# A change to a kernel

A Trainium2 kernel in raw Bass. Each change is traced through the code before it is run; then its result is given, and at the end why.

## The inputs

From the reference program:

~~~python
D_MODEL = 1024
BATCH = 1
SEQ = 1024
DEPTH = 1
DEC_BATCH = 8
DEC_SEQ = 8
PAST_LEN = 1024
PAGE_SIZE = 128
HEAD_DIM = 64
NSA_HEADS = 8
NSA_KV_HEADS = 2
NSA_GROUP = NSA_HEADS // NSA_KV_HEADS
NSA_W = NSA_HEADS * HEAD_DIM
NSA_KV_W = NSA_KV_HEADS * HEAD_DIM
CMP_LEN = 32
CMP_STRIDE = 16
CMP_HID = 128
SLC_BLOCK = 64
SLC_TOPK = 16
WINDOW = 512
RET_HEADS = 4
RET_W = RET_HEADS * HEAD_DIM
RET_CHUNK = 64
MEM_HEADS = 4
MEM_W = MEM_HEADS * HEAD_DIM
N_MEM = 256
MIX_W = NSA_W + RET_W + MEM_W
IN_SIZES = (NSA_W, 2 * NSA_KV_W, 2 * NSA_KV_W, 2 * NSA_KV_W, 3 * NSA_HEADS, NSA_W, RET_W, RET_W, RET_W, RET_W, MEM_W, MEM_W)
IN_W = 2 * NSA_W + 6 * NSA_KV_W + 3 * NSA_HEADS + 4 * RET_W + 2 * MEM_W
Q_BLOCK = 128
ROPE_BASE = 10000.0
EPS = 1e-6
NEG_INF = -1e30
SCALE = HEAD_DIM ** -0.5
kernel_name = 'hymba_nsa_retention_decoder_step'
_drawn_inputs = setup_inputs
def setup_inputs(seed: int = 0) -> dict:
    key = jax.random.key(seed)
    ks = jax.random.split(key, 24)
    f32 = jnp.float32
    nrm = lambda k, s, sc: jax.random.normal(k, s, f32) * sc
    n_pages = PAST_LEN // PAGE_SIZE
    n_used = DEC_BATCH * n_pages
    n_pool = n_used + n_used // 4
    wb = min(WINDOW, PAST_LEN)
    page_table = jax.random.permutation(ks[8], n_pool)[:n_used].reshape(DEC_BATCH, n_pages).astype(jnp.int32)
    return {
        'x_prompt': nrm(ks[0], (BATCH, SEQ, D_MODEL), 1.0),
        'mem_prompt': nrm(ks[1], (BATCH, N_MEM, D_MODEL), 1.0),
        'x_sample': nrm(ks[2], (DEC_BATCH, DEC_SEQ, D_MODEL), 1.0),
        'cache_nsa_cmp': nrm(ks[3], (DEPTH, n_pool, PAGE_SIZE, 2, NSA_KV_HEADS, HEAD_DIM), 1.0),
        'cache_nsa_slc': nrm(ks[4], (DEPTH, n_pool, PAGE_SIZE, 2, NSA_KV_HEADS, HEAD_DIM), 1.0),
        'cache_nsa_win': nrm(ks[5], (DEPTH, DEC_BATCH, wb, 2, NSA_KV_HEADS, HEAD_DIM), 1.0),
        'state_ret': nrm(ks[6], (DEPTH, DEC_BATCH, RET_HEADS, HEAD_DIM, HEAD_DIM), 1.0),
        'cache_mem': nrm(ks[7], (DEPTH, DEC_BATCH, N_MEM, 2, MEM_HEADS, HEAD_DIM), 1.0),
        'page_table': page_table,
        'ln_mix': 1.0 + nrm(ks[9], (DEPTH, D_MODEL), 0.05),
        'w_in': nrm(ks[10], (DEPTH, D_MODEL, IN_W), D_MODEL ** -0.5),
        'cmp_pe': nrm(ks[11], (DEPTH, 2, CMP_LEN, HEAD_DIM), 0.1),
        'cmp_w1': nrm(ks[12], (DEPTH, 2, CMP_LEN * HEAD_DIM, CMP_HID), (CMP_LEN * HEAD_DIM) ** -0.5),
        'cmp_b1': nrm(ks[13], (DEPTH, 2, CMP_HID), 0.02),
        'cmp_w2': nrm(ks[14], (DEPTH, 2, CMP_HID, HEAD_DIM), CMP_HID ** -0.5),
        'ret_gn': 1.0 + nrm(ks[15], (DEPTH, RET_W), 0.05),
        'ln_mem': 1.0 + nrm(ks[16], (DEPTH, D_MODEL), 0.05),
        'w_mem_kv': nrm(ks[17], (DEPTH, D_MODEL, 2 * MEM_W), D_MODEL ** -0.5),
        'w_out': nrm(ks[18], (DEPTH, MIX_W, D_MODEL), MIX_W ** -0.5),
        'ln_final': 1.0 + nrm(ks[19], (D_MODEL,), 0.05),
    }
def setup_inputs(seed=0):
    import zlib
    import numpy as np
    out = dict(_drawn_inputs(seed))
    spreads = {}
    factors = {'cache_nsa_cmp': 2.764,
     'cache_nsa_slc': 4.878,
     'cmp_pe': 5.637,
     'cmp_b1': 8.0,
     'ret_gn': 4.299,
     'cache_mem': 3.24}
    for name, (base, spread) in spreads.items():
        noise = np.random.default_rng([zlib.crc32(name.encode()), seed]).standard_normal(out[name].shape)
        drawn = base * np.exp(spread * noise) if base else spread * noise
        out[name] = jnp.asarray(drawn.astype(out[name].dtype))
    for name, factor in factors.items():
        out[name] = (out[name] * factor).astype(out[name].dtype)
    return out
~~~

## The kernel

This version passes the check below. Parts that the changes do not touch are left out, as marked.

~~~python
import numpy as np
import concourse.bass as bass
from concourse import mybir
F32 = mybir.dt.float32
F32R = mybir.dt.float32r
BF16 = mybir.dt.bfloat16
I32 = mybir.dt.int32
ALU = mybir.AluOpType
ACT = mybir.ActivationFunctionType
AX = mybir.AxisListType
D = 1024
T = 1024
NDB, DS = 8, 8
NS_TOK = NDB * DS
PAST, PAGE, NPOOL = 1024, 128, 80
NPG = PAST // PAGE
HD = 64
QT = T // 128
NT = QT + 1
NM = 256
WIN = 512
INW = 3352
# ... lines 23 to 26 left out
C_QN, C_KVC, C_KVS, C_KVW, C_G, C_ZN, C_QR, C_ZR, C_QM, C_ZM = 0, 512, 768, 1024, 1280, 1304, 1816, 2584, 2840, 3096
# ... lines 28 to 35 left out
def constants():
# ... lines 37 to 46 left out
    rb, rs = r // 64, r % 8
# ... lines 48 to 81 left out
        self.nc, self.at, self.tag = nc, at, tag
# ... lines 83 to 87 left out
class Link:
    def __init__(self, eng, sem):
        self.eng, self.sem, self.n = eng, sem, 0
    def do(self, ins):
        self.n += 1
        ins.then_inc(self.sem, 1)
    def wait(self):
        self.eng.wait_ge(self.sem, self.n)
    def step(self, ins):
        self.do(ins)
        self.wait()
def build(nc, io):
# ... lines 100 to 102 left out
    def S(name):
        if name not in sem:
            sem[name] = nc.alloc_semaphore(name)
        return sem[name]
    hD = nc.dram_tensor("h_scratch", [T + NS_TOK, INW], F32, kind="Internal").ap()
# ... lines 108 to 124 left out
    ident = fix("ident", [128, 128])
# ... lines 126 to 132 left out
    OC = fix("OC", [128, NT, 256])
# ... lines 134 to 139 left out
    HST = 4
# ... lines 141 to 146 left out
    z_at = ra.at
# ... lines 148 to 151 left out
    psum = nc.alloc_psum_tensor("psum", [128, 8 * 512], F32)
    bank = lambda b, n=512: psum[:, 512 * b:512 * b + n]
# ... lines 154 to 162 left out
    g_at = rc.at
# ... lines 164 to 195 left out
    rt = [rg(f"rt{i}", [128, 512]) for i in range(2)]
    assert rg.at <= g_end, (rg.at, g_end)
# ... lines 198 to 203 stand in the diff
    rp = Region(nc, arena, "p_")
    split_at = rp.at
    QA = [rp(f"QA{i}", [128, 12, 128], F32R) for i in range(2)]
    qb1_at = rp.at
    rp.at += 12 * 128 * 4
    QB = [rp("QB0", [128, 12, 128], F32R), nc.alloc_sbuf_tensor_at("p_QB1", [128, 12, 128], F32R, offset=qb1_at)]
    assert rp.at <= split_at + 2 * (4 * 4 * WMAX) + 2 * (KT * 4 * WMAX) and qb1_at + 12 * 128 * 4 >= split_at + 2 * (4 * 4 * WMAX) + KT * 4 * WMAX
# ... lines 211 to 220 stand in the diff
    PTs = [rp(f"PT{i}", [128, 512]) for i in range(NPT0)]
    assert rp.at >= z_at, (rp.at, z_at)
    qd1_at = rp.at
    qd1 = rp("qd1", [128, 12, 128])
# ... lines 225 to 230 left out
    rp.at += 2 * NEAR_W
    cmpb0 = rp("cmpb0", [128, 64], BF16)
    ks_at = rp.at
    KS = rp("KS", [128, 2, T], F32R)
    KW = rp("KW", [128, 2, NC + T + NC], F32R)
    v_at = rp.at
    V = rp("V", [128, 2, QT, 128])
    KM = rp("KM", [128, 4, NM], F32R)
    VM = rp("VM", [128, 2, 256])
    rk = Region(nc, rp.at, "pk_")
# ... lines 241 to 248 stand in the diff
    SG = ru("SG", [128, 2, NPG, 256])
    MK = nc.alloc_sbuf_tensor_at("s_MK", [128, 4, 2, 512], F32, offset=sg_at)
    wg_at = ru.at
    WG = ru("WG", [128, 2, 4, 256])
    ru.at = wg_at + 4 * 2 * 512 * 4
# ... lines 254 to 259 left out
    QP = ru("QP", [128, NDB, 64])
    QM = ru("QM", [128, 2, NDB, 32])
    PC = ru("PC", [128, 64])
    pw_at = ru.at
    PW = ru("PW", [128, WIN + 64])
# ... lines 265 to 269 left out
    PTS = ru("PTS", [128, 15, 128])
# ... lines 271 to 275 left out
    kvn = ru("kvn", [128, 512])
# ... lines 277 to 280 left out
    pp = ru("pp", [128, 64])
    sc = ru("sc", [128, 2, 14])
    sel = ru("sel", [128, 16])
    smx, snb, ssm, rs3 = ru("smx", [128, 10]), ru("snb", [128, 8]), ru("ssm", [128, 10]), ru("rs3", [128, 3])
    zs = ru("zs", [NS_TOK, D])
    pt = ru("pt", [1, NDB * NPG], I32)
    gs = ru("gs", [NS_TOK, 24])
# ... lines 288 to 293 stand in the diff
    dwhi = [rd(f"whi{i}", [128, KT, 512], F32R) for i in range(2)]
    dwlo = [rd(f"wlo{i}", [128, KT, 512], F32R) for i in range(2)]
    gf = rd("gf", [128, D])
    assert rd.at <= ident_at, (rd.at, ident_at)
    mt = [nc.alloc_sbuf_tensor_at(f"d_mt{i}", [128, D], F32, offset=at) for i, at in enumerate((qd0_at, qd1_at))]
    rd = Region(nc, split_at, "d_")
    dxh = [rd(f"xh{i}", [128, KT, 128], F32R) for i in range(2)]
    dxl = [rd(f"xl{i}", [128, KT, 128], F32R) for i in range(2)]
    xr = [rd(f"xr{i}", [128, D]) for i in range(2)]
    assert rd.at <= split_at + 4 * 12 * 128 * 4
    rd = Region(nc, ks_at, "d_")
# ... lines 305 to 316 stand in the diff
    FIRST, SECOND = by_first[0:2]
    TILES = [6, 1, 0, 7, 5, 2, 3, 4]
    par = {i: k % 2 for k, i in enumerate(TILES)}
    rank = {i: k // 2 for k, i in enumerate(TILES)}
# ... lines 321 to 328 stand in the diff
    D_ORDER = [QT] + sorted(range(QT), key=lambda i: of_tile[i][-1])
    NITEM = NDB // 2 + 1
# ... lines 331 to 334 left out
    MEM_CHUNKS = (6, 14)
# ... lines 336 to 340 left out
    def trunk():
        jobs, steps, late = [], [], []
# ... lines 343 to 394 left out
        for j in range(2, NCH):
            tiles = (NT, NT + 1) if j in MEM_CHUNKS else range(NT)
# ... lines 397 to 414 left out
    proj_jobs, b_steps = trunk()
# ... lines 416 to 424 left out
    last_job, first_job = {}, {}
    for q, (j, t) in enumerate(proj_jobs):
        last_job[j] = q
        first_job.setdefault(j, q)
    def wait_stored(eng, q):
        for i in range(HST):
            eng.wait_ge(S(f"h_out{i}"), 16 * len(range(i, q + 1, HST)))
# ... lines 432 to 452 left out
        at = (KT if CHUNKS[e[1]][0] else 0) + k
        return gcol[:, at:at + 1]
    def split_hi(act, e, halves):
        for half in halves:
# ... lines 457 to 462 left out
            raw, hi, _ = split_views(e, half)
# ... lines 464 to 468 left out
    def split_lo(dve, e, halves):
        for half in halves:
# ... lines 471 to 473 left out
            if e[0] == "w":
                for k in range(4):
                    dve.wait_ge(S("w_hi"), before + k + 1)
                    ins = nc.vector.scalar_tensor_tensor(out=lo[:, k], in0=raw[:, k], scalar=split_gain(e, 4 * half + k), in1=hi[:, k].bitcast(F32), op0=ALU.mult, op1=ALU.subtract)
# ... lines 478 to 494 left out
        ch, cl = tile_col(t) + (NS_TOK if t > QT else 0), tile_col(t) - (NS_TOK if t > QT else 0)
# ... lines 496 to 505 left out
        at = tile_col(n) + (NS_TOK if n > QT and dst is xhi or n == QT and dst is xlo else -NS_TOK if n > QT else 0)
        return (xhi if n == QT else dst)[:, 4 * g:4 * g + 4, at:at + tile_rows(n)]
    def sp_trunk(sp):
# ... lines 509 to 519 left out
        for what, n in b_steps:
# ... lines 521 to 542 left out
            elif what == "load_r":
                load_r(sp, n)
                if n == 2:
                    sp.wait_ge(S("r_zero"), 2)
                    for i in range(4):
                        pr, par = i // 2, i % 2
# ... lines 549 to 555 left out
            elif what == "r_s_out":
                sp.wait_ge(S("r_ns"), 4)
                for i in range(4):
                    pr, par = i // 2, i % 2
# ... lines 560 to 590 left out
        ch = Link(pool, S("r_pool"))
# ... lines 592 to 606 left out
        for what, n in b_steps:
# ... lines 608 to 756 left out
        for what, n in b_steps:
# ... lines 758 to 832 left out
        rows, other = slice(64 * kv, 64 * kv + 64), slice(64 - 64 * kv, 128 - 64 * kv)
        return KM[rows, kv::2, :], KM[other, kv::2, :], psum[rows, 2048:2560].rearrange("p (h m) -> p h m", h=2)
    def act_trunk(act):
# ... lines 836 to 845 left out
        for what, n in b_steps:
# ... lines 847 to 929 left out
            elif what == "ktr":
                act.wait_ge(S("p_ktr"), n + 1)
                for kv in range(2):
                    hv, _, src = k_views(n, kv)
                    nc.scalar.copy(hv, src).then_inc(S("p_khi"), 1)
    def dve_trunk(dve):
        ch = Link(dve, S("x_dve"))
# ... lines 937 to 957 left out
        for what, n in b_steps:
# ... lines 959 to 975 left out
            elif what == "ev" and proj_jobs[n][1] == QT:
# ... lines 977 to 980 left out
                dst, at = hst[n % HST][0:NS_TOK, 0:w_n[j]], 512 * (n % 4)
# ... lines 982 to 987 left out
            elif what == "ev" and not by_act(proj_jobs[n][0]):
# ... lines 989 to 992 left out
                dst = hst[n % HST][0:tile_rows(t), 0:w_n[j]]
                if turned(j, t):
                    _, tok = turned_parts(j, t)
# ... lines 996 to 999 left out
            elif what == "tr":
                dve.wait_ge(S("c_hi"), n + 1)
                if n < 8:
                    dst, src = pe_views(n, ctlo)
                    hv, _ = pe_views(n, cthi)
                    nc.vector.tensor_tensor(dst, src, hv.bitcast(F32), ALU.subtract).then_inc(S("c_pel"), 1)
                dst, src = ct_views(n, ctlo)
                hv, _ = ct_views(n, cthi)
# ... lines 1008 to 1106 left out
    class retention_dve:
# ... lines 1108 to 1168 left out
        def finish(self):
            dve, ch = self.dve, self.ch
            v, sd, rs = small[:, 80:116], small[:, 116:152], small[:, 116:152]
# ... lines 1172 to 1175 left out
            for n in range(NT):
# ... lines 1177 to 1179 left out
                nc.vector.tensor_tensor(oc, oc, rs[0:r, 4 * n:4 * n + 4].rearrange("p (h o) -> p h o", o=1).to_broadcast([r, 4, HD]), ALU.mult).then_inc(S("r_done"), 1)
    def rsqrt_polish(dve, ch, y, v, tmp, done=None):
# ... lines 1182 to 1189 left out
            dve.wait_ge(done, 1)
    SM = 28
    NPAIR = NDB // 2
# ... lines 1193 to 1200 stand in the diff
        if l >= 16:
            m = l - 16
            return [(at + j, 24 + 2 * m + j, 3, 2 * m + j, 0, NM, [(base + 512 * j, NM)], 256 * j) for j in range(2)]
        g, j = l // 4, l % 2
        h, k0 = g + 4 * j, 0 if l % 4 < 2 else max(0, i - WIN // 128)
        n = 128 * (i + 1 - k0)
        halves = [(base, n)] if n <= 512 else [(base, n // 2), (base + 512, n // 2)]
        if l % 4 < 2:
            return [(at, 6 * g + j, 0, h, 0, n, halves, 0)]
        if k0 == 0:
            halves = [(base + NC, n)] if n + NC <= 512 else [(base + NC, n // 2), (base + 512 + NC, n // 2)]
            c_at = base
        else:
            c_at = base + 512 + (n // 2 if i == QT - 1 else 448)
        return [(at, 6 * g + 2 + j, 1, h, k0, n, halves, 0), (at + 1, 6 * g + 4 + j, 2, h, 0, 64, [(c_at, NC)], 640)]
# ... lines 1216 to 1231 left out
        for _, _, b, h, _, _, views, _ in softmaxes(v):
# ... lines 1233 to 1237 left out
    def tiles_of(v):
        return [(a, k, 128) for a, s in enumerate(softmaxes(v)) for k in range((s[5] + 127) // 128)]
# ... lines 1240 to 1255 left out
    def schedule():
        chunks, steps, waiting, outs = [], [], [], []
        act_of, turn, ranks = [], [0], {}
        def add(c):
# ... lines 1260 to 1265 left out
        def add_p(v, tiles):
            add(("p", v, tiles))
            c = len(chunks) - 1
            ranks[c] = len(ranks)
            for o in outs:
                o[1] += 1
            while outs and outs[0][1] >= 3:
                write(outs.pop(0)[0])
            return c
# ... lines 1275 to 1277 left out
        def pv():
            pair = waiting.pop(0)
            steps.append(("pv", pair))
            v = chunks[pair[1]][1]
            a, k, _ = chunks[pair[1]][2][-1]
            n = unit_block[v]
            if v == last_of_block[n] and a == 1 and 128 * (k + 1) >= softmaxes(v)[a][5]:
                steps.append(("ot", n))
                outs.append([n, 0])
        groups = sample_groups()
        first = 8
# ... lines 1289 to 1323 stand in the diff
                    steps.append(("load_q", later[k]))
            for what, n in groups.pop(0) if v >= first and groups else []:
                if what == "t":
                    add(n)
# ... lines 1328 to 1357 left out
    p_chunks, p_steps, p_act = schedule()
# ... lines 1359 to 1362 left out
    def wait_chunk_read(eng, c):
        if chunk_act(c):
            eng.wait_ge(S("pt_act"), chunks_before(c + 1, chunk_act))
        else:
            eng.wait_ge(S("pt_dve"), c + 1 - chunks_before(c + 1, chunk_act))
# ... lines 1368 to 1371 left out
                wait_chunk_read(eng, max(of))
    place = {c: k for k, c in enumerate(p_chunks) if c[0] != "p"}
# ... lines 1374 to 1379 stand in the diff
    for what, n in p_steps:
        if what == "pv":
# ... lines 1382 to 1386 left out
        at, n = s[6][0]
# ... lines 1388 to 1398 left out
    def sm_count(v):
        return softmaxes(v)[-1][0] + 1
    def chunks_final_dve(c):
        return c + 1 - chunks_before(c + 1, chunk_act)
    def wait_norm(eng, n):
        eng.wait_ge(S("pt_dve"), chunks_final_dve(place["o", n]))
# ... lines 1405 to 1410 left out
    def y_out(n, jj):
        t = D_ORDER[n]
        dst = io["y_prompt"][0, 128 * t:128 * t + 128, :] if t < QT else io["y_sample"].rearrange("b s d -> (b s) d")
        return dst if jj is None else dst[:, 512 * jj:512 * jj + 512]
    def sp_attend(sp):
# ... lines 1416 to 1444 left out
        for what, n in p_steps:
# ... lines 1446 to 1455 left out
            elif what == "load_fin":
                sp.wait_ge(S("o_out"), 16 * (NPAIR + 2))
                for b in range(NDB):
                    sp.dma_start(on_s[DS * b:DS * b + DS], oD[64 * b:64 * b + 64, :].rearrange("(h s) (r d) -> s h r d", s=DS, d=HD)).then_inc(S("on_in"), 16)
                    sp.dma_start(om_s[DS * b:DS * b + DS], omD[32 * b:32 * b + 32, :].rearrange("(h s) d -> s h d", s=DS)).then_inc(S("on_in"), 16)
            elif what == "load_w":
                if n == 0:
                    sp.wait_ge(S("p_tr"), place["sv", NPAIR - 1] + 1)
# ... lines 1464 to 1466 left out
            elif what == "load_m":
                t = D_ORDER[n]
                if n == 0:
                    sp.wait_ge(S("p_qs"), 3 * (QT - 1))
                    sp.wait_ge(S("s_mxo"), 16)
                    sp.dma_start(gf[:], io["ln_final"].rearrange("(o n) -> o n", o=1).to_broadcast([128, D])).then_inc(S("d_const"), 16)
                if n >= 2:
                    sp.wait_ge(S("p_tr"), x_last[n - 2] + 1)
                sp.wait_ge(*mix_done(t))
                sp.dma_start(mt[n % 2][0:tile_rows(t)], mD[128 * t:128 * t + tile_rows(t), :]).then_inc(S(f"d_m{n % 2}"), 16)
            elif what == "load_x":
                t = D_ORDER[n]
                if n == 0:
                    sp.wait_ge(S("p_qk"), NV)
                if n >= 2:
                    sp.wait_ge(S("d_sum"), 2 * (n - 1))
                sp.dma_start(xr[n % 2][0:tile_rows(t)], x_rows[t]).then_inc(S(f"d_x{n % 2}"), 16)
            elif what == "y" and n == NT - 1:
                sp.wait_ge(S("d_y"), 2 * n + 2)
# ... lines 1486 to 1495 left out
    def pe_attend(pe, finish):
        pe.wait_ge(S("p_klo"), 10)
        wait_evac(pe, max(q for q, (j, _) in enumerate(proj_jobs) if not by_act(j)))
# ... lines 1499 to 1523 left out
        def transposes(c):
            kind = p_chunks[c]
            if c >= 3:
                wait_chunk_read(pe, c - 3)
            o = bank(4 + c % 3)
# ... lines 1529 to 1545 stand in the diff
                pe.wait_ge(S(f"d_m{d % 2}"), 16 * (d // 2 + 1))
                for j in range(4):
                    l = nc.tensor.transpose(o[:, 128 * j:128 * j + r], mt[d % 2][0:r, 512 * part + 128 * j:512 * part + 128 * j + 128], ident[0:r, 0:r])
# ... lines 1549 to 1580 left out
            elif kind[0] == "kt":
                _, p, k = kind
# ... lines 1583 to 1602 left out
            elif kind[0] == "ss":
                _, p, a = kind
                wait_chunks_read(pe, [place["kt", p, a], place["kt", p, a + 2]])
                l = pair_scores(o, p, lambda par: KTs[:, par, 512 * a:512 * a + 512])
            elif kind[0] == "st":
                _, p, part = kind
# ... lines 1609 to 1611 left out
            else:
                p = kind[1]
                wait_chunks_read(pe, [place["st", p, part] for part in range(4)])
                pair = ((0, slice(0, 64)), (1, slice(64, 128)))
# ... lines 1616 to 1631 left out
        def pv(pair):
            v = p_chunks[pair[0]][1]
            i, l = UNITS[v]
            if pair[0] == p_index[0]:
                pe.wait_ge(S("p_v"), 32)
            if v == first_mem:
                pe.wait_ge(S("p_k2"), 32)
            wait_chunks_read(pe, pair)
            if l >= 16:
                sides = [[(p, k, 128) for p, (a, k, _) in enumerate(p_chunks[pair[0]][2]) if a == j] for j in range(2)]
            else:
                sides = [[(p, k, w) for p, (_, k, w) in enumerate(p_chunks[pair[0]][2])]] * 2
            for m in range(len(sides[0])):
                for j in range(2):
                    p, k, w = sides[j][m]
                    vj = v if l >= 16 else v + j
# ... lines 1648 to 1660 stand in the diff
            if d == 0:
                pe.wait_ge(S("dw_split"), 8)
                pe.wait_ge(S("p_exp"), SM * QT)
# ... lines 1664 to 1677 left out
        for what, n in p_steps:
# ... lines 1679 to 1715 left out
    def split_dst(c, lo):
        _, i, part = p_chunks[c]
# ... lines 1718 to 1731 left out
    def act_attend(act):
        act.wait_ge(S("h_mm"), len(proj_jobs))
        def sample_exp(p, j):
            act.wait_ge(S("s_nb"), 3 * p + j + 1)
            dst = (PC[:, 0:63], PW[:], PSl[:])[j]
            nc.scalar.activation(dst, dst, ACT.Exp, bias=snb[:, 4 + j:5 + j], scale=SCALE, accum_out=ssm[:, 4 + j:5 + j]).then_inc(S("s_exp"), 1)
# ... lines 1738 to 1753 stand in the diff
                                         accum_out=ssum[:, par[i], s[1]:s[1] + 1]).then_inc(S("p_exp"), 1)
            elif what == "t":
                kind = p_chunks[n]
                if kind[0] == "x":
                    act.wait_ge(S("p_tr"), n + 1)
                    if kind[1] < 2:
                        act.wait_ge(S("p_qk"), NV)
                    else:
                        act.wait_ge(S("d_mm"), 2 * (kind[1] - 1))
                    nc.scalar.copy(split_dst(n, False), split_src(n)).then_inc(S("p_shi"), 1)
                elif chunk_act(n):
                    if kind[0] == "p":
                        pt_copy(act, nc.scalar.copy, n, S("pt_act"))
# ... lines 1767 to 1777 stand in the diff
            elif what == "copy_kv":
                if n == 0:
                    wait_stored(act, len(proj_jobs) - 1)
# ... lines 1781 to 1809 left out
    def dve_attend(dve):
        ch = Link(dve, S("p_dve"))
        dve.wait_ge(S("h_mm"), len(proj_jobs))
        dve.wait_ge(S("p_maskb"), 1)
        def maxima(v):
            dve.wait_ge(S("p_qk"), v + 1)
            for s in softmaxes(v):
                g = s[0]
                if g >= NNB:
                    dve.wait_ge(S("p_exp"), g - NNB + 1)
                if s[2] == 3:
                    nc.vector.tensor_reduce(out=nb[:, g % NNB:g % NNB + 1], in_=s_view(s), op=ALU.max, axis=AX.X, negate=True).then_inc(S("p_nb"), 1)
# ... lines 1822 to 1847 stand in the diff
            dve.wait_ge(S(sem), count)
        def sample_chunk(c):
            kind, o = p_chunks[c], bank(4 + c % 3)
            dve.wait_ge(S("p_tr"), c + 1)
            if kind[0] == "sq":
                nc.vector.tensor_copy(qT[:], o).then_inc(S("pt_dve"), 1)
            elif kind[0] == "mq":
                g = kind[1]
                nc.vector.tensor_copy(PM[:], o[:, 0:256]).then_inc(S("pt_dve"), 1)
# ... lines 1857 to 1866 left out
                nc.vector.scalar_tensor_tensor(out=t, in0=oh[:, 3], scalar=colc[:, 9:10], in1=t, op0=ALU.mult, op1=ALU.add).then_inc(S("pt_dve"), 1)
# ... lines 1868 to 1874 left out
                nc.vector.tensor_tensor(PW[:, WIN:WIN + 64], o[:, 128:192], m, ALU.add).then_inc(S("pt_dve"), 1)
# ... lines 1876 to 1880 left out
                nc.vector.tensor_copy(pp[:, 1:64], o[:, 0:63]).then_inc(S("pt_dve"), 1)
# ... lines 1882 to 1888 left out
            else:
# ... lines 1890 to 1898 left out
                nc.vector.scalar_tensor_tensor(out=t[:], in0=oh[:, :, 1], scalar=colc[:, 5:6], in1=t[:], op0=ALU.mult, op1=ALU.add).then_inc(S("pt_dve"), 1)
                wait_chunk_read(dve, c)
                nc.vector.tensor_tensor(t[:], t[:], rs3[:].rearrange("p (r o) -> p r o", o=1).to_broadcast([128, 3, HD]), ALU.mult).then_inc(S("s_o"), 1)
        for what, n in p_steps:
            if what == "max":
                maxima(n)
            elif what == "t":
                kind = p_chunks[n][0]
                if kind == "x":
                    dve.wait_ge(S("p_shi"), split_rank[n] + 1)
# ... lines 1909 to 1915 stand in the diff
                        sample_copy(dve, nc.vector.tensor_copy, n, S("pt_dve"))
                    else:
# ... lines 1918 to 1924 stand in the diff
                ch.step(nc.vector.reciprocal(ssm[:, 8:9], ssm[:, 4:5]))
                nc.vector.tensor_scalar(PC[:, 0:63], PC[:, 0:63], ssm[:, 8:9], None, ALU.mult).then_inc(S("s_pcn"), 1)
# ... lines 1927 to 1933 left out
            elif what == "mw":
                wait_chunk_read(dve, place["sw", n])
# ... lines 1936 to 1974 left out
    def pool_mix_sample(pool, ch, n):
# ... lines 1976 to 1985 left out
        elif n == 3:
            pool.tensor_tensor(zs[:, 512:768], OC[0:NS_TOK, QT], zs[:, 512:768], ALU.mult).then_inc(S("s_mix"), 1)
            pool.tensor_tensor(zm, om_s[:], zm, ALU.mult).then_inc(S("s_mix"), 1)
        else:
# ... lines 1990 to 2048 stand in the diff
                split = 3 * q_rank[i] + part + 1
                pool.wait_ge(S(f"p_q{par[i]}"), 32 * (rank[i] + 1))
                if prev[i] is not None:
                    pool.wait_ge(S("p_qk"), of_tile[prev[i]][-1] + 1)
                to = slice(4 * part, 4 * part + 4)
                raw = qd[par[i]][:, to, :]
                pool.tensor_copy(QA[par[i]][:, to, :], raw).then_inc(S("p_qh"), 1)
                pool.wait_ge(S("p_qh"), 3 * q_rank[i] + part + 1)
                pool.tensor_tensor(QB[par[i]][:, to, :], raw, QA[par[i]][:, to, :].bitcast(F32), ALU.subtract).then_inc(S("p_qs"), 1)
# ... lines 2058 to 2065 stand in the diff
                    rows = slice(64 * kv, 64 * kv + 64)
                    pool.tensor_copy(QP[rows, :, 32 * kv:32 * kv + 32].rearrange("p b (g s) -> p b g s", g=4),
                                     qT[rows, 0:256].rearrange("p (g b s) -> p b g s", g=4, b=NDB)).then_inc(S("s_q"), 1)
                    for pr in range(2):
                        c0 = 8 * (2 * pr + kv)
                        pool.tensor_copy(QM[rows, pr, :, c0:c0 + 8], qT[rows, 384 + 64 * pr:448 + 64 * pr].rearrange("p (b s) -> p b s", b=NDB)).then_inc(S("s_q"), 1)
                pool.wait_ge(S("s_q"), 6)
# ... lines 2073 to 2087 stand in the diff
            elif what == "fin":
                pool_mix_sample(pool, ch, n)
    with nc.Block() as block:
        @block.sync
        def _(sp):
# ... lines 2093 to 2097 left out
        def _(pe):
            pe_attend(pe, pe_trunk(pe))
        @block.scalar
        def _(act):
# ... lines 2102 to 2104 left out
        def _(dve):
# ... lines 2106 to 2108 left out
        def _(pool):
# ... lines 2110 to 2117 left out
def kernel(**inputs):
# ... lines 2119 to 2121 left out
    arrays, io = {}, {}
    for name, a in {**inputs, **constants()}.items():
        a = np.ascontiguousarray(a)
        arrays[f"in_{name}"] = a
        io[name] = nc.dram_tensor(f"in_{name}", a.shape, mybir.dt.from_np(a.dtype), kind="ExternalInput").ap()
    for name, shape in _OUTS:
        io[name] = nc.dram_tensor(f"out_{name}", shape, F32, kind="ExternalOutput").ap()
# ... lines 2129 to 2131 left out
~~~

## The check

Each version is built for the chip and then run in the instruction-level simulator with its race detector on. The run must end, and the outputs must be finite and agree with the reference within bounds. A version can fail by a data race, a semaphore race, a deadlock, NaN or inf, wrong values, a read of memory that it has not written, or a refusal by the build. The simulator fills memory that was never written with NaN and refuses most reads of bytes that still belong to an earlier tile.

## Change 1, to the kernel above

~~~diff
--- before.py
+++ after.py
@@ -198,6 +198,9 @@
     rrow = rg("rrow", [128, T])
     assert rg.at <= LIMIT, (rg.at, LIMIT)
     NNB = 6
+    NRW = 8
+    NDG = 4
+    NSLOT = 4
     NC = 64
     NPT = 8
     NPT0 = 5
@@ -211,10 +214,9 @@
     P = [rp(f"P{i}", [128, T]) for i in range(2)]
     rs = Region(nc, kcp_at, "p_")
     ssum = rs("ssum", [128, 2, 28])
-    gw = rs("gw", [128, 2, 28])
     assert rs.at <= kcp_at + 512
     nb = rp("nb", [128, NNB])
-    rw = rp("rw", [128, 2, 8])
+    rw = rp("rw", [128, NRW, 2])
     zt = [rp(f"zt{i}", [128, D]) for i in range(2)]
     gt = [rp(f"gt{i}", [128, 24]) for i in range(2)]
     pt_at = rp.at
@@ -241,8 +243,8 @@
     Ktok = rk("Ktok", [128, 2, QT, 128])
     Kmt = rk("Kmt", [128, 2, 256])
     PTs += [rp(f"PT{i}", [128, 512]) for i in range(NPT0, NPT)]
-    OT = rp("OT", [128, 384])
-    Oi = [rp(f"Oi{i}", [128, 6, HD]) for i in range(2)]
+    P.append(rp("P2", [128, T]))
+    OTs = [rp("OT0", [128, 128])]
     assert rk.at <= rp.at <= LIMIT, (rk.at, rp.at, LIMIT)
     ru = Region(nc, BASE, "s_")
     sg_at = ru.at
@@ -288,6 +290,8 @@
     cnew = ru("cnew", [128, 4 * 64 + 8])
     on_s = ru("on_s", [NS_TOK, 8, 3, HD])
     om_s = ru("om_s", [NS_TOK, 4, HD])
+    DG = [ru(f"DG{i}", [128, 128]) for i in range(NDG)]
+    OTs.append(ru("OT1", [128, 128]))
     assert ru.at <= ident_at, (ru.at, ident_at)
     rd = Region(nc, BASE, "d_")
     dwraw = [rd(f"wraw{i}", [128, 4, 512]) for i in range(2)]
@@ -305,12 +309,11 @@
     yt = [rd(f"yt{i}", [128, D]) for i in range(2)]
     yo = [rd(f"yo{i}", [128, D]) for i in range(2)]
     assert rd.at <= v_at
-    NG = 5
     PAIRS = [(6, 1), (7, 0), (5, 2), (4, 3)]
-    BLOCKS = [(pair[j], g) for pair in PAIRS for j, g in ((0, 0), (0, 1), (1, 0), (1, 1), (0, 2), (1, 2), (1, 3), (1, 4), (0, 3), (0, 4))]
-    UNITS = [(i, l) for i, g in BLOCKS for l in (range(4 * g, 4 * g + 4) if g < 4 else (16, 17))]
+    BLOCKS = [(pair[j], g) for pair in PAIRS for j, g in ((0, 0), (0, 1), (1, 0), (1, 1), (0, 2), (1, 2), (1, 3), (1, 4), (1, 5), (0, 3), (0, 4), (0, 5))]
+    UNITS = [(i, l) for i, g in BLOCKS for l in (range(4 * g, 4 * g + 4) if g < 4 else (12 + g,))]
     NV = len(UNITS)
-    unit_block = [b for b, (i, g) in enumerate(BLOCKS) for _ in range(4 if g < 4 else 2)]
+    unit_block = [b for b, (i, g) in enumerate(BLOCKS) for _ in range(4 if g < 4 else 1)]
     last_of_block = {b: v for v, b in enumerate(unit_block)}
     of_tile = {i: [v for v, u in enumerate(UNITS) if u[0] == i] for i in range(QT)}
     by_first = sorted(range(QT), key=lambda i: of_tile[i][0])
@@ -321,8 +324,8 @@
     prev = {i: TILES[k - 2] if k >= 2 else None for k, i in enumerate(TILES)}
     later = {i: TILES[k + 2] if k + 2 < QT else None for k, i in enumerate(TILES)}
     q_rank = {i: k - 1 for k, i in enumerate(by_first)}
-    gate_rank = {i: k for k, i in enumerate(TILES[0:2] + sorted(TILES[2:], key=lambda i: of_tile[prev[i]][-1]))}
     last_block = {i: unit_block[of_tile[i][-1]] for i in range(QT)}
+    oc_rank = {i: k for k, i in enumerate(by_first)}
     assert all(prev[i] is None or of_tile[prev[i]][-1] < of_tile[i][0] for i in range(QT))
     per_unit = lambda l: 1 if l < 16 and l % 4 < 2 else 2
     sm_before = [sum(per_unit(l) for _, l in UNITS[:v]) for v in range(NV)]
@@ -1193,8 +1196,6 @@
     T_NEWS, T_NEWW, T_CMP = 12, 13, 14
     S_CHUNKS = [[(0, 128), (1, 128), (2, 128), (3, 128)], [(4, 128), (5, 128), (6, 128), (7, 128)],
                 [(8, 128), (9, 128), (10, 128), (11, 128)], [(T_NEWS, 64), (T_NEWW, 64), (T_CMP, 64)]]
-    def numbers(g):
-        return slice(6 * g, min(6 * g + 6, SM))
     def softmaxes(v):
         i, l = UNITS[v]
         base, at = 1024 * ((v + 1) % 2), sm_before[v]
@@ -1289,35 +1290,44 @@
         q_at = {}
         for i in by_first[1:]:
             for part in range(3):
-                free = of_tile[prev[i]][-1] - 1 if prev[i] is not None else 2
+                free = of_tile[prev[i]][-1] - 1 if prev[i] is not None else 3
                 v = max(of_tile[i][0] - 11 + 2 * part, free + part)
                 assert v + 1 < of_tile[i][0], (i, part, v)
                 q_at.setdefault(v, []).append((i, part))
-        z_at = {of_tile[prev[i]][-1] + 6: i for i in TILES[2:]}
+        z_at = {of_tile[prev[i]][-1] + 7: i for i in TILES[2:]}
+        z_at.update({1: FIRST, 9: SECOND})
+        g_at = {of_tile[prev[i]][-1] + 1: i for i in TILES[2:]}
         steps.append(("load_q", later[FIRST]))
         for v in range(2):
             steps.extend([("qk", v), ("max", v), ("sm", v)])
-        for v in range(NV):
-            i, l = UNITS[v]
+        for v in range(NV + 1):
+            if v < NV:
+                steps.append(("rw", v))
             if v + 2 < NV:
                 steps.extend([("qk", v + 2), ("max", v + 2)])
-            tiles = tiles_of(v)
-            mine = []
-            for f in range(0, len(tiles), 4):
-                mine.append(add_p(v, tiles[f:f + 4]))
-                if l >= 16:
-                    waiting.append((mine[-1], mine[-1]))
-                elif l % 2:
-                    waiting.append((partner[len(mine) - 1], mine[-1]))
-            partner = mine
-            while waiting and (l % 2 == 0 or l >= 16) and waiting[0][1] not in mine:
-                pv()
+            if v > 0:
+                u, l = v - 1, UNITS[v - 1][1]
+                tiles = tiles_of(u)
+                mine = []
+                for f in range(0, len(tiles), 4):
+                    mine.append(add_p(u, tiles[f:f + 4]))
+                    if l >= 16:
+                        waiting.append((mine[-1], mine[-1]))
+                    elif l % 2:
+                        waiting.append((partner[len(mine) - 1], mine[-1]))
+                partner = mine
+                while waiting and (l % 2 == 0 or l >= 16) and waiting[0][1] not in mine:
+                    pv()
             if v + 2 < NV:
                 steps.append(("sm", v + 2))
+            if v == NV:
+                break
+            if v in g_at:
+                steps.append(("load_g", g_at[v]))
             if v in z_at:
                 steps.append(("load_z", z_at[v]))
-            if v - 4 in z_at:
-                steps.append(("gates", z_at[v - 4]))
+            if v == 6:
+                steps.append(("zero", 0))
             for k, part in q_at.get(v, []):
                 steps.append(("q", (k, part)))
                 if part == 2 and later[k] is not None:
@@ -1374,6 +1384,7 @@
     p_index = [k for k, c in enumerate(p_chunks) if c[0] == "p"]
     p_rank = {c: n for n, c in enumerate(p_index)}
     last_chunk = {p_chunks[c][1]: c for c in p_index}
+    sm_chunk = {softmaxes(p_chunks[c][1])[a][0]: c for c in p_index for a, _, _ in p_chunks[c][2]}
     x_last = {c[1]: k for k, c in enumerate(p_chunks) if c[0] == "x"}
     split_rank = {c: n for n, c in enumerate([k for k, c in enumerate(p_chunks) if c[0] == "x"])}
     pv_freed, ot_pv, n_pv = {}, {}, 0
@@ -1529,17 +1540,16 @@
             if kind[0] == "p":
                 _, v, tiles = kind
                 sms = softmaxes(v)
-                pe.wait_ge(S("p_exp"), sm_count(v) - len(sms) + 1 + tiles[-1][0])
-                if v in (2, 3):
-                    pe.wait_ge(S("p_zero"), 2)
+                pe.wait_ge(S("p_dg"), sms[tiles[-1][0]][0] + 1)
+                if v == 2:
+                    pe.wait_ge(S("p_zero"), 3)
                 for j, (a, k, w) in enumerate(tiles):
                     at = sms[a][7] + 128 * k
-                    l = nc.tensor.transpose(o[0:w, 128 * j:128 * j + 128], P[v % 2][:, at:at + w], ident[:])
+                    l = nc.tensor.matmul(o[0:w, 128 * j:128 * j + 128], P[v % 3][:, at:at + w], DG[sms[a][0] % NDG][:], start=True, stop=True)
             elif kind[0] == "o":
                 n = kind[1]
                 pe.wait_ge(S("p_ot"), n + 1)
-                for j in range((numbers(BLOCKS[n][1]).stop - numbers(BLOCKS[n][1]).start) // 2):
-                    l = nc.tensor.transpose(o[:, 128 * j:128 * j + 128], OT[:, 128 * j:128 * j + 128], ident[:])
+                l = nc.tensor.transpose(o[:, 0:128], OTs[n % 2][:], ident[:])
             elif kind[0] == "x":
                 _, d, part = kind
                 r = tile_rows(D_ORDER[d])
@@ -1648,13 +1658,14 @@
                     a = j if l >= 16 else p_chunks[pair[j]][2][p][0]
                     _, num, b, h, k0, keys = softmaxes(vj)[a][0:6]
                     g = unit_block[vj]
-                    if j == 0 and k == 0 and num in (0, 6, 12, 18, 24) and g >= 1:
-                        pe.wait_ge(S("p_ot"), g)
-                    at = 512 * 7 + 128 * ((num - numbers(num // 6).start) // 2)
+                    first = k == 0 and b in (0, 3)
+                    if j == 0 and first and g >= NSLOT:
+                        pe.wait_ge(S("p_ot"), g - NSLOT + 1)
+                    at = 512 * 7 + 128 * (g % NSLOT)
                     kv = HD * (h // 4)
                     val = VM[:, k, HD * h:HD * h + HD] if b == 3 else VC[0:w, NDB, kv:kv + HD] if b == 2 else V[:, b, k0 + k, kv:kv + HD]
                     i_mm = nc.tensor.matmul(psum[64 * j:64 * j + 64, at:at + 128], val, PTs[p_rank[pair[j]] % NPT][0:w, 128 * p:128 * p + 128],
-                                            start=k == 0, stop=128 * (k + 1) >= keys, skip_group_check=True)
+                                            start=first, stop=b >= 2 and 128 * (k + 1) >= keys, skip_group_check=True)
             i_mm.then_inc(S("p_pv"), 1)
         def project(d):
             pe.wait_ge(S("pt_dve"), chunks_final_dve(x_last[d]))
@@ -1738,16 +1749,16 @@
         for what, n in p_steps:
             if what == "sm":
                 v, (i, l) = n, UNITS[n]
-                if v >= 2:
-                    act.wait_ge(S("p_tr"), last_chunk[v - 2] + 1)
+                if v >= 3:
+                    act.wait_ge(S("p_tr"), last_chunk[v - 3] + 1)
                 if v == of_tile[i][0] and prev[i] is not None:
-                    wait_norm(act, last_block[prev[i]])
+                    act.wait_ge(S("p_rw"), of_tile[prev[i]][-1] + 1)
                 if v < 2 and i > 4:
-                    act.wait_ge(S("p_zero"), 2)
+                    act.wait_ge(S("p_zero"), 3)
                 act.wait_ge(S("p_nb"), sm_count(v))
                 for s in softmaxes(v):
                     g = s[0]
-                    dst = P[v % 2][:, s[7]:s[7] + s[5]]
+                    dst = P[v % 3][:, s[7]:s[7] + s[5]]
                     if len(s[6]) == 2:
                         dst = dst.rearrange("p (a b) -> p a b", a=2)
                     nc.scalar.activation(dst, s_view(s), ACT.Exp, bias=nb[:, g % NNB:g % NNB + 1], scale=1.0 if s[2] == 3 else -1.0,
@@ -1767,11 +1778,10 @@
                     else:
                         sample_copy(act, nc.scalar.copy, n, S("pt_act"))
             elif what == "ot":
-                c = numbers(BLOCKS[n][1])
                 act.wait_ge(S("p_pv"), ot_pv[n])
-                if n >= 1:
-                    act.wait_ge(S("p_tr"), place["o", n - 1] + 1)
-                nc.scalar.copy(OT[:, 0:64 * (c.stop - c.start)], bank(7, 64 * (c.stop - c.start))).then_inc(S("p_ot"), 1)
+                if n >= 2:
+                    act.wait_ge(S("p_tr"), place["o", n - 2] + 1)
+                nc.scalar.copy(OTs[n % 2][:], bank(7)[:, 128 * (n % NSLOT):128 * (n % NSLOT) + 128]).then_inc(S("p_ot"), 1)
             elif what == "copy_win":
                 act.dma_start(io["new_win_s"][0, :, 0:WIN - DS].rearrange("b t a k d -> b (t a k d)").rearrange("b (c e) -> b c e", c=16),
                               io["cache_nsa_win"][0, :, DS:WIN].rearrange("b t a k d -> b (t a k d)").rearrange("b (c e) -> b c e", c=16)).then_inc(S("out_done"), 16)
@@ -1822,26 +1832,30 @@
                 else:
                     nc.vector.tensor_tensor_reduce(out=s_view(s), in0=s_view(s), in1=mask_view(v, s), scale=-1.0, scalar=3.0e38, op0=ALU.add, op1=ALU.min,
                                                    accum_out=nb[:, g % NNB:g % NNB + 1]).then_inc(S("p_nb"), 1)
-        def weights(n):
-            i, us = BLOCKS[n][0], numbers(BLOCKS[n][1])
-            w = rw[:, n % 2, 0:us.stop - us.start]
-            dve.wait_ge(S("p_exp"), sm_count(last_of_block[n]))
-            if n >= 2:
-                wait_norm(dve, n - 2)
-            ch.step(nc.vector.reciprocal(w, ssum[:, par[i], us]))
-            dve.wait_ge(S("p_gw"), gate_rank[i] + 1)
-            nc.vector.scalar_tensor_tensor(out=w, in0=w, scalar=1e30, in1=gw[:, par[i], us], op0=ALU.min, op1=ALU.mult).then_inc(S("p_rw"), 1)
-        def normalize(c):
+        def weights(v):
+            i, (first, num) = UNITS[v][0], softmaxes(v)[0][0:2]
+            n = len(softmaxes(v))
+            step = 2 if n == 2 and num < 24 else 1
+            w = rw[:, v % NRW, 0:n]
+            dve.wait_ge(S("p_exp"), sm_count(v))
+            if v >= NRW:
+                dve.wait_ge(S("p_dg"), sm_count(v - NRW))
+            r = nc.vector.reciprocal(w, ssum[:, par[i], num:num + step * (n - 1) + 1:step])
+            if i == 0:
+                ch.step(r)
+                r = nc.vector.tensor_scalar(w, w, 1e30, None, ALU.min)
+            r.then_inc(S("p_rw"), 1)
+        def mix(c):
             n = p_chunks[c][1]
-            us = numbers(BLOCKS[n][1])
-            n_g = us.stop - us.start
-            w = rw[:, n % 2, 0:n_g]
+            i, g = BLOCKS[n]
+            z = zt[par[i]]
             dve.wait_ge(S("p_tr"), c + 1)
-            dve.wait_ge(S("p_rw"), n + 1)
-            if n >= 2:
-                dve.wait_ge(S("p_mix"), n - 1)
-            nc.vector.tensor_tensor(Oi[n % 2][:, 0:n_g, :], bank(4 + c % 3, n_g * HD).rearrange("p (u d) -> p u d", d=HD),
-                                    w.rearrange("p (u o) -> p u o", o=1).to_broadcast([128, n_g, HD]), ALU.mult).then_inc(S("pt_dve"), 1)
+            dve.wait_ge(S(f"p_z{par[i]}"), 48 * (rank[i] + 1))
+            if g < 4:
+                z = z[:, 0:512].rearrange("p (j g d) -> p g j d", j=2, g=4)[:, g]
+            else:
+                z = z[:, 256 + 128 * g:384 + 128 * g].rearrange("p (j d) -> p j d", j=2)
+            nc.vector.tensor_tensor(z, bank(4 + c % 3)[:, 0:128].rearrange("p (j d) -> p j d", j=2), z, ALU.mult).then_inc(S("pt_dve"), 1)
         def sample_top(j, of, count, sem):
             ch.step(nc.vector.tensor_reduce(out=smx[:, j:j + 1], in_=of, op=ALU.max, axis=AX.X))
             nc.vector.tensor_scalar(snb[:, j:j + 1], smx[:, j:j + 1], -SCALE, None, ALU.mult).then_inc(S(sem), 1)
@@ -1909,7 +1923,7 @@
                     nc.vector.tensor_tensor(split_dst(n, True), split_src(n), split_dst(n, False).bitcast(F32), ALU.subtract).then_inc(S("pt_dve"), 1)
                 elif not chunk_act(n):
                     if kind == "o":
-                        normalize(n)
+                        mix(n)
                     elif kind == "p":
                         pt_copy(dve, nc.vector.tensor_copy, n, S("pt_dve"))
                     elif kind in ("mk", "mt", "kt", "st"):
@@ -1918,7 +1932,7 @@
                         if kind == "sq":
                             dve.wait_ge(S("s_zero"), 6)
                         sample_chunk(n)
-            elif what == "ot":
+            elif what == "rw":
                 weights(n)
             elif what == "nc":
                 dve.wait_ge(S("s_exp"), 3 * n + 1)
@@ -1990,59 +2004,50 @@
             pool.tensor_tensor(z, on_s[:, :, 0], z, ALU.mult).then_inc(S("s_mix"), 1)
             pool.wait_ge(S("s_mix"), 3)
             pool.dma_start(mD[T:T + NS_TOK, :], zs[:]).then_inc(S("s_mxo"), 16)
-    def pool_mix_group(pool, ch, n):
-        i, g = BLOCKS[n]
-        z, o = zt[par[i]], Oi[n % 2]
-        wait_norm(pool, n)
-        if g == 0:
-            pool.wait_ge(S(f"p_z{par[i]}"), 48 * (rank[i] + 1))
-            ch.do(pool.tensor_tensor(z[:, 512:768], OC[:, i], z[:, 512:768], ALU.mult))
-        if g == 4:
-            pool.tensor_tensor(z[:, 768:1024], o[:, 0:4].rearrange("p h d -> p (h d)"), z[:, 768:1024], ALU.mult).then_inc(S("p_mix"), 1)
-            return
-        on = o[:].rearrange("p (b j) d -> p b (j d)", b=3)
-        ch.step(pool.tensor_tensor(on[:, 0], on[:, 0], on[:, 1], ALU.add))
-        ch.step(pool.tensor_tensor(on[:, 0], on[:, 0], on[:, 2], ALU.add))
-        zn = z[:, 0:512].rearrange("p (j g d) -> p g j d", j=2, g=4)[:, g]
-        pool.tensor_tensor(zn, o[:, 0:2], zn, ALU.mult).then_inc(S("p_mix"), 1)
-    def pool_gates(pool, i):
-        pool.wait_ge(S(f"p_g{par[i]}"), 16 * (rank[i] + 1))
-        if prev[i] is not None:
-            wait_norm(pool, last_block[prev[i]])
-        g = gt[par[i]][:].rearrange("p (b j g) -> p g b j", b=3, j=2)
-        w = gw[:, par[i], 0:24].rearrange("p (g b j) -> p g b j", b=3, j=2)
-        for b in range(3):
-            k = pool.tensor_copy(w[:, :, b], g[:, :, (b + 1) % 3])
-        k.then_inc(S("p_gw"), 1)
+    def pool_diagonals(pool, v):
+        i, l = UNITS[v]
+        pool.wait_ge(S("p_rw"), v + 1)
+        if v == of_tile[i][0]:
+            pool.wait_ge(S(f"p_g{par[i]}"), 16 * (rank[i] + 1))
+        for a, (g, num, b, h, *_) in enumerate(softmaxes(v)):
+            if g >= NDG:
+                pool.wait_ge(S("p_tr"), sm_chunk[g - NDG] + 1)
+            w = rw[:, v % NRW, a:a + 1]
+            if b == 3:
+                pool.tensor_scalar(DG[g % NDG][:], ident[:], w, None, ALU.mult).then_inc(S("p_dg"), 1)
+            else:
+                c = 8 * ((b + 1) % 3) + h
+                pool.tensor_scalar(DG[g % NDG][:], ident[:], w, gt[par[i]][:, c:c + 1], ALU.mult, ALU.mult).then_inc(S("p_dg"), 1)
     def pool_attend(pool):
         ch = Link(pool, S("p_pool"))
         pool.wait_ge(S("h_mm"), len(proj_jobs))
-        for i in range(2):
-            pool.memset(P[i][:, 704:768], 0.0).then_inc(S("p_zero"), 1)
-        wait_stored(pool, len(proj_jobs) - 1)
+        wait_stored(pool, last_job[5])
+        def load_g(i):
+            if prev[i] is not None:
+                pool.wait_ge(S("p_dg"), sm_count(of_tile[prev[i]][-1]))
+            pool.dma_start(gt[par[i]][:], hD[128 * i:128 * i + 128, C_G:C_G + 24]).then_inc(S(f"p_g{par[i]}"), 16)
         def load_z(i):
             rows = slice(128 * i, 128 * i + 128)
             if prev[i] is not None:
                 pool.wait_ge(S(f"p_mxo{par[i]}"), 16 * rank[i])
-            pool.dma_start(gt[par[i]][:], hD[rows, C_G:C_G + 24]).then_inc(S(f"p_g{par[i]}"), 16)
             for o, c, n in ((0, C_ZN, 512), (512, C_ZR, 256), (768, C_ZM, 256)):
                 pool.dma_start(zt[par[i]][:, o:o + n], hD[rows, c:c + n]).then_inc(S(f"p_z{par[i]}"), 16)
-        load_z(FIRST)
-        load_z(SECOND)
-        ch.step(pool.memset(gw[:, :, 24:28], 1.0))
-        pool_gates(pool, FIRST)
-        pool_gates(pool, SECOND)
-        pool.memset(QP[:], 0.0).then_inc(S("s_zero"), 1)
-        pool.memset(QM[:], 0.0).then_inc(S("s_zero"), 1)
-        pool.memset(pp[:], 0.0).then_inc(S("s_zero"), 1)
-        pool.memset(sel[:], 0.0).then_inc(S("s_zero"), 1)
-        pool.memset(PC[:], 0.0).then_inc(S("s_zero"), 1)
-        pool.memset(rs3[:], 1.0).then_inc(S("s_zero"), 1)
-        pool.wait_ge(S("s_zero"), 6)
-        pool.memset(PTS[64:128, T_NEWS:T_CMP + 1], 0.0).then_inc(S("s_zero"), 1)
-        pool.memset(kvn[NS_TOK:128], 0.0).then_inc(S("s_zero"), 1)
-        pool.wait_ge(S("s_zero"), 8)
-        mixed = split = 0
+        def zeros():
+            pool.memset(QP[:], 0.0).then_inc(S("s_zero"), 1)
+            pool.memset(QM[:], 0.0).then_inc(S("s_zero"), 1)
+            pool.memset(pp[:], 0.0).then_inc(S("s_zero"), 1)
+            pool.memset(sel[:], 0.0).then_inc(S("s_zero"), 1)
+            pool.memset(PC[:], 0.0).then_inc(S("s_zero"), 1)
+            pool.memset(rs3[:], 1.0).then_inc(S("s_zero"), 1)
+            pool.wait_ge(S("s_zero"), 6)
+            pool.memset(PTS[64:128, T_NEWS:T_CMP + 1], 0.0).then_inc(S("s_zero"), 1)
+            pool.memset(kvn[NS_TOK:128], 0.0).then_inc(S("s_zero"), 1)
+            pool.wait_ge(S("s_zero"), 8)
+        load_g(FIRST)
+        load_g(SECOND)
+        for i in range(3):
+            pool.memset(P[i][:, 704:768], 0.0).then_inc(S("p_zero"), 1)
+        made = split = 0
         for what, n in p_steps:
             if what == "q":
                 i, part = n
@@ -2058,8 +2063,7 @@
             elif what == "t" and p_chunks[n][0] == "sq":
                 wait_chunk_read(pool, n)
                 pool.wait_ge(S("s_zero"), 6)
-                if mixed:
-                    pool.wait_ge(S("p_mix"), mixed)
+                pool.wait_ge(S("p_dg"), made)
                 if split:
                     pool.wait_ge(S("p_qs"), split)
                 for kv in range(2):
@@ -2073,15 +2077,25 @@
                 pool.tensor_copy(KTn[:], qT[:, 256:384].rearrange("p (r c) -> p r c", r=2)).then_inc(S("s_q"), 1)
             elif what == "norm":
                 i, g = BLOCKS[n]
-                pool_mix_group(pool, ch, n)
-                mixed = n + 1
+                if g == 0:
+                    z = zt[par[i]][:, 512:768]
+                    pool.wait_ge(S(f"p_z{par[i]}"), 48 * (rank[i] + 1))
+                    pool.tensor_tensor(z, OC[:, i], z, ALU.mult).then_inc(S("p_oc"), 1)
                 if n == last_block[i]:
-                    pool.wait_ge(S("p_mix"), n + 1)
+                    wait_norm(pool, n)
+                    pool.wait_ge(S("p_oc"), oc_rank[i] + 1)
                     pool.dma_start(mD[128 * i:128 * i + 128, :], zt[par[i]][:]).then_inc(S(f"p_mxo{par[i]}"), 16)
+            elif what == "rw":
+                pool_diagonals(pool, n)
+                made = sm_count(n)
+            elif what == "load_g":
+                load_g(n)
             elif what == "load_z":
+                if n == FIRST:
+                    wait_stored(pool, len(proj_jobs) - 1)
                 load_z(n)
-            elif what == "gates":
-                pool_gates(pool, n)
+            elif what == "zero":
+                zeros()
             elif what == "y" and n < NT - 1:
                 pool.wait_ge(S("d_y"), 2 * n + 2)
                 pool.dma_start(y_out(n, None), y_both(n)).then_inc(S(f"y_out{n % 2}"), 16)
~~~

### Trace

**Step 1: the hunks in order.**
- Constants `NRW = 8`, `NDG = 4`, `NSLOT = 4`.
- `gw` goes; `rw` becomes `[128, NRW, 2]`.
- `OT` and `Oi` go; `P2` and `OT0` come in at the end of `rp`.
- Four `DG` tiles and `OT1` come in at the end of `ru`.
- Blocks: group 4 splits into groups 4 and 5, one memory unit each.
- `gate_rank` goes, `oc_rank` comes; `numbers` goes.
- Schedule: `rw` step per unit, P transposes one unit later, `load_g`, `load_z`, `zero` steps.
- `sm_chunk` maps a softmax to its chunk.
- PE: chunk p is a matmul against `DG`; chunk o is one transpose of `OTs[n % 2]`.
- PE pv: three branches accumulate in one 128-column slot of bank 7, `g % NSLOT`.
- ACT: P ring of three, one slot copied per `ot`.
- DVE: `weights` per unit, `mix` in place on `zt`.
- Pool: diagonals, gate loads, zeros, the `OC` product and the `mD` store.

**Step 2: space.** In `rp`, the removed tiles take 1536 + 2·1536 = 4608 bytes per partition. The added ones take 4096 + 512 = 4608. The total does not move. `rw` is 16 words before and after. In `ru` 5·512 = 2560 bytes are added before `assert ru.at <= ident_at`; several `ru` lines are left out, so this sum cannot be formed.

**Step 3: blocks and units.** One pair gives units 0-3, 4-7 (tile 6), 8-11, 12-15 (tile 1), 16-19 (6), 20-27 (1), 28, 29 (1, memory), 30-33 (6), 34, 35 (6, memory). `12 + g` gives 16 and 17. Every four-unit block starts on an even index, and parity is tested on `l`, so the partner logic holds. The last tile-1 unit is 29 and the last tile-6 unit 35.

**Step 4: is the weighted transpose right?** `matmul(o, P[:, at:at+w], DG)` gives P.T @ diag(w), which is the transpose with each query column scaled. Both operands are F32 in SBUF, and the output has 128 columns in one bank. Several `start=True` matmuls in bank 4 + c % 3 each finish alone on disjoint columns, so cleared bits lose nothing.

The gate column is `8 * ((b + 1) % 3) + h`. The old view `(b j g)` with `(b + 1) % 3` and h = g + 4j gives the same column. The reciprocal slice for l % 4 ≥ 2 takes `num` and `num + 2`, and memory takes `num` and `num + 1`; both fit `softmaxes`.

**Step 5: can a zero sum give inf?** The clamp stays only for `i == 0`. Compressed blocks need 32 tokens, so a query in any later tile sees one, the b = 0 and b = 1 branches include the query itself, and the memory scores take no mask. With the clamp, 1e30 times an ident zero is zero. The b = 2 tile also reads columns 704:768, perhaps stale exp values of at most 1; these become at most about 1e30 in PT rows 64-127. The old version met stale columns there too (units 0 and 1 write 896 columns), so the `VC` rows that they meet must already hold zero for its result to be right. The product stays finite and zero.

**Step 6: never-written bytes of P2.** Unit 2 uses P[2], writes 0:640 and 640:704, and reads up to 768. The memset covers 704:768 for all three, with PE waiting `p_zero` ≥ 3 at v == 2. Unit 3 uses P[0], already covered. ACT also waits 3 for units 0 and 1, whose exp crosses column 704. Unit 5 reuses P[2] after `last_chunk[2]`.

**Step 7: does Kmt still live where P2 is cleared?** `rk` starts where PT5 starts. Kmt lies at 8192..10240 there, and the P2 memset lands at 6144 + 2816 = 8960..9216. Pool waits `h_mm` for all jobs and `wait_stored(pool, last_job[5])`. Whether the PE transposes of Kmt precede the last projection is in left-out lines. This stays open.

**Step 8: accumulation in bank 7.** `first = k == 0 and b in (0, 3)`. For a NSA block, b = 0 tile 0 starts, and b = 1 and b = 2 then add on set bits. The PSUM page of the Trainium skill says that a start clears the whole bank on the quadrants written. j = 0 writes quadrants 0-1 and j = 1 writes 2-3. pv pairs leave a FIFO, so a block is complete before the next start. Finished slots lose bits but keep data.

**Step 9: bank 7 between ACT and PE.** The old wait was `p_ot >= g`, and the new one is `g - NSLOT + 1`. Block 5 needs `p_ot` ≥ 2, so the copy of block 4 is not ordered by it. Another edge exists: block 0's `ot` falls in iteration 5, before `sm 7`. Block 1's first pv falls in iteration 7 after `qk 9`, which reuses unit 7's score banks and so follows exp 7. That orders this pair.

For memory units the distance shrinks. Block 6 ends with unit 27, its `ot` is in iteration 29, and unit 28's pv comes in iteration 30. `qk 32` needs exp 30, issued in iteration 28, before that `ot`. No printed edge orders this ACT read of slot 2 against the PE write of slot 3. The bytes are disjoint and the bank is the same. The same PSUM page calls simultaneous access a collision on silicon. In time, the copy of 128 columns starts when the last pv ends, while PE must first run `qk 32` and a chunk of matmuls, so overlap looks unlikely; ACT being late is the remaining way.

**Step 10: rings.** DG slot g % 4: unit v with two softmaxes reuses those of unit v - 2 at the latest, whose chunk is issued in iteration v - 1 before `rw v`. No cycle. `rw` slot v % 8 waits `p_dg` of v - 8. `ssum` reuse waits `p_rw` of the previous tile's last unit: exp 36 is issued in iteration 34, after rw 29. OTs waits o-chunk n - 2.

**Step 11: loads.** Tile 7 loads its gates in iteration 30 and z in 36, with first unit 36. Tile 0 uses 36 and 42, with first unit 44. `load_z` waits `p_mxo`, whose store follows block 8 (`ot` in iteration 31, written a few chunks later) before 36, and block 11 (`ot` 37, written by about 39) before 42. FIRST's load in iteration 1 waits for all stores, and these do not wait for that load. That gates are stored by `last_job[5]` rests on the left-out `CHUNKS`.

**Step 12: mix.** The o-transpose gives columns (j d). z for g < 4 is picked as `[:, g]` with j, d; groups 4 and 5 take 768:896 and 896:1024. Pool's product covers 512:768, disjoint. The store waits `wait_norm` and `p_oc` in `by_first` order, which is the order of g == 0 blocks. PSUM is one input and z in SBUF the other, legal for the Vector engine. Pool's diagonals touch only SBUF, with one or two F32 pointer scalars.

**Step 13: DG against the output weights.** `rd` from BASE covers 86016 bytes up to `gf`. Whether DG sits above that depends on left-out `ru` lines.

**Step 14: weighing.** No printed line gives a certain failure: values, ring depths and waits agree. The riskiest new access is the slot copy of bank 7 beside the next block's pv. The slot wait keeps the bytes apart and the qk/exp chain orders the four-unit blocks, but the memory blocks rest on timing. After it come the early clear inside Kmt's bytes and DG's place. The forecast is that the version passes, with a bank or data race as the main alternative.

Verdict before the run: it passes the check (chance of passing: 60 in 100).

### Result

The version failed with a data race.

~~~text
PsumBankConflict: PSUM bank conflict (core 0): PE WRITE(psum) and the earlier Activation READ(psum) both use PSUM bank 7, partitions 0-31, and nothing orders them: the earlier instruction is Activation instruction #397 and engine PE is only synchronized with Activation instructions through #396.
Prior Instruction I-10416 : ACT TensorCopy wait:S[p_tr]>=55 out=[dt.float32@p_OT0_149_set:[[128, 128], [1, 128]]] in=[dt.float32@psum_set+3840:[[4096, 128], [1, 128]]]  update:S[p_ot]++1
Current Instruction I-6291 :  PE Matmult wait:S[p_ot]>=4 out=[dt.float32@psum_set+3968:[[4096, 64], [1, 128]]] in=[dt.float32@p_PT0_128_set:[[512, 128], [1, 128]], dt.float32@p_VM_142_set:[[512, 128], [1, 64]]] start_tensor_calc=True stop_tensor_calc=False tile_size=(128, 64) tile_position=(0, 0) 
~~~

## Trying a fix

Step 9 found this fault. Instruction #397 copies block 6 from slot 2, offset 3840; I-6291 starts memory block 7 in slot 3, offset 3968. Its `p_ot` count, 7 - 4 + 1 = 4, leaves that copy unordered. Bank 7 needs the previous block's copy finished.

~~~diff
--- before.py
+++ after.py
@@ -1660,6 +1660,6 @@
                     g = unit_block[vj]
                     first = k == 0 and b in (0, 3)
-                    if j == 0 and first and g >= NSLOT:
-                        pe.wait_ge(S("p_ot"), g - NSLOT + 1)
+                    if j == 0 and first and g >= 1:
+                        pe.wait_ge(S("p_ot"), g)
                     at = 512 * 7 + 128 * (g % NSLOT)
                     kv = HD * (h // 4)
~~~

Each block's first write to bank 7 now follows all earlier slot copies, and `p_pv` already orders a block's own copy. The new risk is a deadlock through the `OTs` ring. The copy of block 8 needs chunk o of block 6, written in iteration 31 before unit 29's pv, so no cycle appears; the other memory blocks but the last count alike, and no later block's product waits for the last block's copy. Left-out lines about `Kmt`, `DG` and the later projection banks could still hide a second fault. Chance of passing: 82 in 100.

The patched version failed with a data race.

~~~text
RaceCondition: Single-core race (core 0)
WRITE(d_gf_199) without proper synchronization with prior op READ(s_DG0_188) which is PE instruction #5834, but this WRITE is only synchronized with PE instructions through #5828. The current op is SDMA packets on HWDGE queue of SP (qSPDynamicHW) engines 0,1,2,3,4,5,6,7,8,9,10,11,12,13,14,15 (#222 on engine 0).
Prior Instruction I-8696 :  PE Matmult out=[dt.float32@psum_set+2944:[[4096, 128], [1, 128]]] in=[dt.float32@s_DG0_188_set:[[128, 128], [1, 128]], dt.float32@p_P1_120_set+384:[[1024, 128], [1, 128]]] start_tensor_calc=True stop_tensor_calc=True tile_size=(128, 128) tile_position=(0, 0)  update:S[p_tr]++1
[cut]
~~~

### A second try, on top of the first

The `PsumBankConflict` is gone; a fault that it hid now shows. SP's DMA writes `gf` over `DG0`, which PE #5834 still reads for `P1`, while SP is ordered only through #5828; the rest is cut. `gf` ends 86016 bytes above `BASE`, and change 1 put `DG` at the end of `ru`, inside `gf`. `load_m` 0 waits for `p_qs` and `s_mxo`, which cover the query splits and the sample tiles, but diagonals are read until the last unit. `OT1` may overlap too and is read until the last o chunk. If `gf` stays on these bytes, the repair must order it after both. Blocking SP early could hold back loads that PE needs first. Pool's `norm` of the last block already waits for that o chunk's reader, so the load moves there, with `s_mxo` kept.

~~~diff
--- before.py
+++ after.py
@@ -1481,5 +1481,4 @@
                     sp.wait_ge(S("p_qs"), 3 * (QT - 1))
                     sp.wait_ge(S("s_mxo"), 16)
-                    sp.dma_start(gf[:], io["ln_final"].rearrange("(o n) -> o n", o=1).to_broadcast([128, D])).then_inc(S("d_const"), 16)
                 if n >= 2:
                     sp.wait_ge(S("p_tr"), x_last[n - 2] + 1)
@@ -2086,4 +2085,7 @@
                     pool.wait_ge(S("p_oc"), oc_rank[i] + 1)
                     pool.dma_start(mD[128 * i:128 * i + 128, :], zt[par[i]][:]).then_inc(S(f"p_mxo{par[i]}"), 16)
+                if n == len(BLOCKS) - 1:
+                    pool.wait_ge(S("s_mxo"), 16)
+                    pool.dma_start(gf[:], io["ln_final"].rearrange("(o n) -> o n", o=1).to_broadcast([128, D])).then_inc(S("d_const"), 16)
             elif what == "rw":
                 pool_diagonals(pool, n)
~~~

The last o chunk follows every `DG` matmul and every `OTs` transpose on PE, and `wait_norm` carries that order to Pool, so `gf` is written after both. A deadlock would need the first use of `gf` to stand before the last `norm` in the left-out schedule lines; that is unlikely but not excluded. A weight tile reaching into `DG0`, or another use of `d_const`, is a smaller risk. Chance of passing: 66 in 100.

The patched version passed the check.

The pass confirms both waits: copies and products of bank 7 are ordered, and `gf` is written after the reads of `DG`. The patch cures both faults. It gives up the lead of up to three blocks not yet copied, though `NSLOT` stays, and loads `gf` later, from Pool. The try's "inside `gf`" says more than the message shows: it proves only that `DG0` shares bytes with `gf`, and where the other `DG` tiles and `OT1` end rests on left-out lines. That an early SP wait blocks needed loads was a guess at left-out lines, and so was the forecast's order of `gf`'s first use; the patched version was not run on a chip.

## Why change 1 failed

The rule that decides the first fault is in its message and on the PSUM page of the Trainium skill: two engines on one bank and 32-partition quadrant must be ordered, disjoint columns included. The kernel before the change waited `p_ot` ≥ g at each block's first product, which is the missing edge.

The second fault falls under another rule: two tiles placed by offset over the same bytes need every reader of the first ordered before the writer of the second. Before the change, `ru` ended with `om_s`, and `s_mxo` closed the mixing that reads the sample tiles. `P`, `OT` and `Oi`, used until the last tile, lay in `rp`. The change brought tiles with that long life into `ru`, and `s_mxo` does not cover their last readers.

A chip is exposed too. The page reports that overlapping accesses raise `PSUM_COLLISION` and mostly give colliding readers wrong data. Whether the accesses overlap in time on a chip is not run.

The trace in hindsight. Step 9 reached the exact pair and then let it go. It wrote "No printed edge orders this ACT read of slot 2 against the PE write of slot 3" and closed with "overlap looks unlikely". A missing edge is what the race detector reports, whatever the durations. Step 14 then said "No printed line gives a certain failure", although step 9's own iteration numbers left the pair open. Its ordering of blocks 0 and 1 through exp 7 and `qk 9` recounts correctly.

Step 13 asked about space only, and left the answer to left-out lines. The printed lines gave the other half: `load_m` 0 waits for `p_qs` and `s_mxo`, and neither follows the last read of `DG`. Any overlap with `gf` was therefore unordered by the printed waits. Step 14 did name the place of `DG` among the risks.

The clear of P2 inside Kmt's bytes, left open in step 7, drew no report, and no line of the patches touches it. The patched version passed with it in place.

To carry over. When one PSUM bank is cut into slots and the wait between the reading engine and TensorE is loosened by the slot count, check order per bank and quadrant for every neighbouring pair, the shortest blocks first. Disjoint columns or a likely time gap are no ordering. When a tile moves into a region that a later phase reuses, compare its last reader with the waits before each overlapping write.
